# A change to a kernel

A Trainium2 kernel in raw Bass. Each change is traced through the code before it is run; then its result is given, and at the end why.

## The inputs

From the reference program:

~~~python
D_MODEL = 1024
BATCH = 1
SEQ = 1024
DEPTH = 1
DEC_BATCH = 8
DEC_SEQ = 8
PAST_LEN = 1024
PAGE_SIZE = 128
D_RNN = D_MODEL
N_RNN_BLOCKS = 8
RNN_BLOCK = D_RNN // N_RNN_BLOCKS
CONV_W = 4
RG_C = 8.0
N_HEADS = 8
HEAD_DIM = 64
KV_DIM = 2 * HEAD_DIM
D_ATTN = N_HEADS * KV_DIM
D_FF = 3 * D_MODEL
FFN_CONV_W = 3
N_BUCKETS = 32
MAX_DISTANCE = 128
Q_BLOCK = 128
EPS = 1e-6
D_IN = D_RNN + 3 * D_ATTN + 2 * D_MODEL
kernel_name = 'hawk_diffattn_gated_merge_convffn_step'
~~~

The reference program's inputs, by name, type and shape:

~~~text
x_prompt: float32 [1, 1024, 1024]
x_sample: float32 [8, 8, 1024]
cache_k: float32 [1, 80, 128, 8, 128]
cache_v: float32 [1, 80, 128, 8, 128]
page_table: int32 [8, 8]
state_rglru_h: float32 [1, 8, 1024]
state_rglru_conv: float32 [1, 8, 3, 1024]
state_ffn_conv: float32 [1, 8, 2, 6144]
w_in: float32 [1, 1024, 6144]
conv_w: float32 [1, 4, 1024]
conv_b: float32 [1, 1024]
rg_w_a: float32 [1, 8, 128, 128]
rg_b_a: float32 [1, 1024]
rg_w_x: float32 [1, 8, 128, 128]
rg_b_x: float32 [1, 1024]
rg_a_param: float32 [1, 1024]
lambda_q1: float32 [1, 64]
lambda_k1: float32 [1, 64]
lambda_q2: float32 [1, 64]
lambda_k2: float32 [1, 64]
subln_g: float32 [1, 128]
rel_bias: float32 [32, 8]
w_out: float32 [1, 1024, 1024]
norm_attn: float32 [1, 1024]
norm_ffn: float32 [1, 1024]
w_up: float32 [1, 1024, 6144]
ffn_conv_w: float32 [1, 3, 6144]
ffn_conv_b: float32 [1, 6144]
w_down: float32 [1, 3072, 1024]
norm_final: float32 [1024]
~~~

## The kernel

This version passes the check below. Parts that the changes do not touch are left out, as marked.

~~~python
import math
from contextlib import ExitStack, contextmanager
import numpy as np
import concourse.bass as bass
from concourse import mybir
F32 = mybir.dt.float32
F32R = mybir.dt.float32r
I32 = mybir.dt.int32
ALU = mybir.AluOpType
ACT = mybir.ActivationFunctionType
D = 1024
SEQ = 1024
DEC_B, DEC_T = 8, 8
# ... lines 14 to 19 left out
CONV_W = 4
DFF = 3 * D
# ... lines 22 to 29 left out
PROMPT_OF = [384, 384, 256]
# ... lines 31 to 55 left out
def flat(ap):
    names = " ".join(f"d{i}" for i in range(len(ap.shape) - 1))
    return ap.rearrange(f"{names} n -> ({names}) n")
# ... lines 59 to 62 left out
    return bass.AP(tensor=ap.tensor, offset=ap.offset, ap=[[0, parts], [1, n]])
def norm_tiles(nc, sb, sem, name, load, gain, dst_hi, dst_lo, ident, ps, NT=9):
# ... lines 65 to 86 left out
    with nc.Block() as block:
# ... lines 88 to 96 left out
        def _(act):
            act.wait_ge(eps_set, 1)
            def body(ts, sample):
# ... lines 100 to 107 left out
                for u, t in enumerate(ts):
                    for q in range(2):
                        act.wait_ge(t_done, 2 * t + q + 1 + 4)
                        act.activation(
                            dst_hi[:, 4 * q:4 * q + 4, bass.ds(128 * t, n)],
                            ps[:, 2 * u + q, :].rearrange("p (k n) -> p k n", k=4)[:, :, 0:n],
                            ACT.Copy).then_inc(hi_done, 1)
            pairs(act, body)
        @block.vector
        def _(dve):
            dve.memset(eps[:, :], EPS).then_inc(eps_set, 1)
            dve.sem_inc(xn_done, 2)
            dve.sem_inc(lo_done, 4)
# ... lines 121 to 140 left out
        def _(pe):
            pe.sem_inc(t_done, 4)
# ... lines 143 to 154 left out
def setup(nc, sb, sem, ins, c):
# ... lines 156 to 172 left out
    ps = c.ps
# ... lines 174 to 196 left out
    with nc.Block() as block:
        @block.sync
        def _(sp):
            for name in ("conv_w", "conv_b", "rg_b_a", "rg_b_x", "rg_a_param"):
                r, n = ROW[name]
                sp.dma_start(prow[r:r + n, :], flat(ins[name])).then_inc(prm_in, 16)
            r, n = ROW["h0"]
            sp.dma_start(prow[r:r + n, :], flat(ins["state_rglru_h"])).then_inc(prm_in, 16)
            r, n = ROW["conv_state"]
            sp.dma_start(prow[r:r + n, :], flat(ins["state_rglru_conv"])).then_inc(prm_in, 16)
# ... lines 207 to 211 left out
            sp.dma_start(frow[0:FCONV_W, :], flat(ins["ffn_conv_w"])).then_inc(frow_in, 16)
            sp.dma_start(frow[FCONV_W:FCONV_W + 1, :], flat(ins["ffn_conv_b"])).then_inc(frow_in, 16)
            sp.dma_start(frow[FCONV_W + 1:FROW, :], flat(ins["state_ffn_conv"])).then_inc(frow_in, 16)
# ... lines 215 to 229 left out
        def _(pool):
            pool.memset(c.ident[:, :], 0.0).then_inc(id_zero, 1)
# ... lines 232 to 267 left out
            def link(ins_):
                n[0] += 1
                ins_.then_inc(chain, 1)
                dve.wait_ge(chain, n[0])
# ... lines 272 to 321 left out
    ring, tbank = {}, {}
# ... lines 323 to 336 left out
def heads(nc, sb, sem, ins, outs, c):
    ps = c.ps
    ring = [ps[:, 0, :], ps[:, 1, :]]
    S = [ps[:, 2:4, :].rearrange("p a n -> p (a n)"), ps[:, 4:6, :].rearrange("p a n -> p (a n)")]
# ... lines 341 to 383 left out
    tmp8 = sb("tmp8", [128, DEC_B], F32)
    NST = 1 + DEC_B + (CONV_W - 1) * (1 + DEC_B)
    stc = sb("stc", [128, NST], F32)
    st_rows = sb("st_rows", [NST, 128], F32)
# ... lines 388 to 394 left out
    bias_in = sem("bias_in")
# ... lines 396 to 430 left out
    ta_done = sem("ta_done")
    m2_done = sem("m2_done")
# ... lines 433 to 438 stand in the diff
    mg_out = sem("mg_out")
    setup_done = sem("heads_fill")
# ... lines 441 to 456 left out
    with nc.Block() as block:
        @block.sync
        def _(sp):
            k_rows = outs["k_rows_prompt"].rearrange("o b (t p) h n -> p (o b t) h n", p=128)
            v_rows = outs["v_rows_prompt"].rearrange("o b (t p) h n -> p (o b t) h n", p=128)
            k_new = outs["k_rows_sample"].rearrange("o b t h n -> (o b t) h n")
            v_new = outs["v_rows_sample"].rearrange("o b t h n -> (o b t) h n")
            def load_w(f, g):
                col = 128 * f + (COL0[g % 6] + 128 * (g // 6))
                sp.dma_start(w_raw[:, g % 3, :, :], w_in[:, :, bass.ds(col, 128)]).then_inc(raw_in[g % 3], 16)
            def body(f, last):
                sp.wait_ge(ttr_done, prev(f, 16, 15))
                sp.dma_start(bias[:, :], c.bias_tiles_dram[bass.ds(f, 1), :, :]
                             .rearrange("a p n -> p (a n)")).then_inc(bias_in, 16)
                sp.wait_ge(rglo_done, prev(f, 1, 0))
                for i, name in enumerate(("rg_w_a", "rg_w_x")):
                    sp.dma_start(rg_raw[:, i, :], ins[name][0, bass.ds(f, 1), :, :]
                                 .rearrange("a p n -> p (a n)")).then_inc(rg_in, 16)
                m = 0
                for s in TURN:
                    if s[0] == "W":
# ... lines 478 to 481 left out
                    if s[0] == "TR":
# ... lines 483 to 486 left out
                        sp.dma_start(big[:, b0:b0 + nb, bass.ds(f, 1), :].rearrange("p t h n -> p t (h n)"),
                                     rows[:, m % 2, 0:nb, :]).then_inc(rows_out[m % 2], 16)
                        if s[2] == 2:
                            sp.dma_start(new[:, bass.ds(f, 1), :].rearrange("p h n -> p (h n)"),
                                         rows[0:NS, m % 2, 2, :]).then_inc(rows_out[m % 2], 16)
                        m += 1
                    if s[0] == "ST":
                        sp.wait_ge(str_done, now(f, 1, 0))
                        at = 0
                        for name, n in (("rglru_h_prompt", 1), ("rglru_h_sample", DEC_B),
                                        ("rglru_conv_prompt", 3), ("rglru_conv_sample", 3 * DEC_B)):
                            sp.dma_start(flat(outs[name])[:, bass.ds(128 * f, 128)], st_rows[at:at + n, :])\
                              .then_inc(st_out, 16)
# ... lines 500 to 504 left out
            sp.sem_inc(mg_out, 16)
            sp.sem_inc(st_out, 64)
            for u in range(2):
                sp.sem_inc(rows_out[u], 64)
# ... lines 509 to 514 left out
            sp.wait_ge(st_out, 64 * (H + 1))
# ... lines 516 to 518 left out
        def _(act):
            act.sem_inc(whi_done, 6)
            act.sem_inc(rst_done, 4)
            act.wait_ge(setup_done, 2)
            def split_w(f, g, ahead):
# ... lines 524 to 532 left out
                act.activation(w_hi[:, g % 2, :, :], w_raw[:, g % 3, :, :], ACT.Copy).then_inc(whi_done, 1)
            split_w(0, K_, False)
            def body(f, last):
                chain = [0]
                def link(ins_):
                    chain[0] += 1
                    ins_.then_inc(act_chain, 1)
                    act.wait_ge(act_chain, ACT_LINKS * f + chain[0])
                m = 0
                for s in TURN:
                    if s[0] == "W" and not (last and s[1] == K_):
                        split_w(f, s[1], s[1] == K_)
                    elif s[0] == "RW":
                        act.wait_ge(rg_in, 32 * f + 32)
                        act.wait_ge(ring_done, prev(f, NRING, RING[("G", 2, "i")]))
                        act.activation(rg_hi[:, :, :], rg_raw[:, :, :], ACT.Copy).then_inc(rghi_done, 1)
                    elif s[0] == "P":
                        g, cc = s[1:]
                        off, n = CHUNKS[cc]
                        np_ = PROMPT_OF[cc]
# ... lines 553 to 555 left out
                        if g == K_:
                            if cc == 0:
                                act.wait_ge(ttr_done, prev(f, 16, 15))
                            act.activation(k_hi[:, off:off + np_], src[:, 0:np_], ACT.Copy).then_inc(khi_done, 1)
# ... lines 560 to 562 left out
                        elif g == V_:
                            act.wait_ge(t_done, cur(f, NTB, TBANK[("TR", K_, cc + 1)] if cc < 2
                                                    else TBANK[("TR", V_, 0)]))
                            act.activation(kvf[:, (3 + cc) % 2, 0:n], src[:, 0:n], ACT.Copy).then_inc(vf_done, 1)
                            act.wait_ge(vf_done, now(f, 3, cc))
                            act.sem_inc(ring_free[e % 2], 1)
                        elif g == XR:
                            if cc == 0:
                                act.wait_ge(y_done, prev(f, 3, 2))
                                act.wait_ge(st_done, prev(f, 1, 0))
# ... lines 573 to 578 left out
                            act.activation(xe[:, base:base + np_], src[:, 0:np_], ACT.Copy).then_inc(xr_done, 1)
                            act.wait_ge(xr_done, now(f, 3, cc))
                            act.sem_inc(ring_free[e % 2], 1)
                        elif g == GA:
# ... lines 583 to 586 left out
                            act.sem_inc(ring_free[e % 2], 1)
                        elif g == GB:
                            act.activation(gb[:, off:off + n], src[:, 0:n], ACT.Sigmoid).then_inc(gb_done, 1)
                            act.wait_ge(gb_done, now(f, 3, cc))
                            act.sem_inc(ring_free[e % 2], 1)
                        if g == XR:
# ... lines 593 to 595 left out
                            act.activation(xc_hi[:, cc % 2, 0:n], xc[:, cc % 2, 0:n], ACT.Copy).then_inc(xchi_done, 1)
                    elif s[0] == "G":
                        cc = s[1]
                        off, n = CHUNKS[cc]
                        for part, dst, name in (("r", rr, "rg_b_a"), ("i", ii, "rg_b_x")):
# ... lines 601 to 607 left out
                            act.sem_inc(ring_free[e % 2], 1)
# ... lines 609 to 613 left out
                    elif s[0] == "TR":
# ... lines 615 to 621 left out
                        act.activation(rows[:, m % 2, 0:nb, :],
                                       tb[:, 0:128 * nb].rearrange("p (b n) -> p b n", b=nb),
                                       ACT.Copy).then_inc(row_done, 1)
                        if g == V_:
# ... lines 626 to 628 left out
                            act.activation(v_hi[:, b0:b0 + nb, :],
                                           tb[:, 0:128 * nb].rearrange("p (b n) -> p b n", b=nb),
                                           ACT.Copy).then_inc(vhi_done, 1)
                        else:
                            act.wait_ge(row_done, now(f, 6, m))
                            act.sem_inc(t_free, 1)
                        m += 1
                    elif s[0] == "ST":
                        act.wait_ge(t_done, cur(f, NTB, TBANK[s]))
                        act.wait_ge(st_out, 64 * f + 64)
                        act.activation(st_rows[:, :], tb[0:NST, 0:128], ACT.Copy).then_inc(str_done, 1)
                        act.wait_ge(str_done, now(f, 1, 0))
                        act.sem_inc(t_free, 1)
# ... lines 642 to 648 left out
                    elif s[0] == "TW":
# ... lines 650 to 655 left out
                        act.activation(wt_hi[:, 4 * part:4 * part + nb, 128 * (j % 2):128 * (j % 2) + 128],
                                       tb[:, 0:128 * nb].rearrange("p (b n) -> p b n", b=nb),
                                       ACT.Copy).then_inc(wthi_done, 1)
                    elif s[0] == "PV":
# ... lines 660 to 663 left out
                        act.activation(oT[:, :], ob[:, 0:256], ACT.Copy).then_inc(sq_done, 1)
# ... lines 665 to 672 left out
        def _(dve):
            dve.memset(eps[:, :], EPS).then_inc(setup_done, 1)
            dve.memset(xe[:, 0:CONV_W - 1], 0.0).then_inc(setup_done, 1)
            dve.sem_inc(wlo_done, 6)
            dve.sem_inc(rglo_done, 1)
            dve.sem_inc(t_free, NTB)
            dve.sem_inc(ttr_done, 16)
            dve.sem_inc(on_done, 4)
            dve.sem_inc(xclo_done, 3)
            dve.sem_inc(y_done, 3)
            dve.sem_inc(st_done, 1)
            for u in range(2):
                dve.sem_inc(ring_free[u], NRING // 2)
# ... lines 686 to 690 left out
            def body(f, last):
                chain = [0]
                def link(ins_):
                    chain[0] += 1
                    ins_.then_inc(dve_chain, 1)
                    dve.wait_ge(dve_chain, DVE_LINKS * f + chain[0])
                m = 0
                for s in TURN:
                    if s[0] == "W" and not (last and s[1] == K_):
                        split_w(f, s[1], s[1] == K_)
                    elif s[0] == "RW":
# ... lines 702 to 708 left out
                        dve.tensor_copy(xs[:, :, 0:CONV_W - 1], hp[:, r0:r0 + 3 * DEC_B]
                                        .rearrange("p (b t) -> p b t", b=DEC_B)).then_inc(hp_done, 1)
                    elif s[0] == "P" and s[1] in (K_, Q_):
                        g, cc = s[1:]
                        off, n = CHUNKS[cc]
                        np_ = PROMPT_OF[cc]
# ... lines 715 to 741 left out
                        dve.sem_inc(ring_free[e % 2], 1)
                    elif s[0] == "P" and s[1] == XR:
                        cc = s[2]
                        off, n = CHUNKS[cc]
                        np_ = PROMPT_OF[cc]
# ... lines 747 to 770 left out
                    elif s[0] == "G":
                        cc = s[1]
                        off, n = CHUNKS[cc]
                        np_ = PROMPT_OF[cc]
# ... lines 775 to 783 left out
                        if cc == 2:
                            a_s = aa[:, np_:n].rearrange("p (b t) -> p b t", b=DEC_B)[:, :, 0]
                            b_s = ii[:, np_:n].rearrange("p (b t) -> p b t", b=DEC_B)[:, :, 0]
                            h0 = hp[:, ROW["h0"][0]:ROW["h0"][0] + DEC_B]
# ... lines 788 to 794 left out
                        else:
                            link(dve.tensor_copy(stc[:, 0:1], yy[:, np_ - 1:np_]))
                            link(dve.tensor_copy(stc[:, 1:1 + DEC_B], yy[:, np_:n]
                                                 .rearrange("p (b t) -> p b t", b=DEC_B)[:, :, DEC_T - 1]))
                            at = 1 + DEC_B
                            link(dve.tensor_copy(stc[:, at:at + 3], xe[:, SEQ:SEQ + 3]))
                            dve.tensor_copy(stc[:, at + 3:NST].rearrange("p (b t) -> p b t", b=DEC_B),
                                            xs[:, :, DEC_T:DEC_T + 3]).then_inc(st_done, 1)
# ... lines 803 to 805 left out
                    elif s[0] == "TR" and s[1] == V_:
# ... lines 807 to 813 left out
                    elif s[0] == "QK":
# ... lines 815 to 817 left out
                        if j == 0:
                            dve.wait_ge(bias_in, 16 * f + 16)
                        dve.wait_ge(qk_done, now(f, 8, j))
                        if j == 0:
                            dve.wait_ge(t_done, prev(f, NTB, TBANK[("TW", 7, 1)]))
# ... lines 823 to 829 stand in the diff
                                                     accum_out=mx[:, i:i + 1]).then_inc(ttr_done, 1)
                        dve.wait_ge(ttr_done, cur(f, 16, 2 * j + 1))
                        dve.tensor_scalar(nmx[:, :], mx[:, :], -1.0, None, ALU.mult).then_inc(nmx_done, 1)
# ... lines 833 to 839 left out
                    elif s[0] == "TW":
# ... lines 841 to 846 left out
                    elif s[0] == "SS":
# ... lines 848 to 853 left out
                    elif s[0] == "FG":
# ... lines 855 to 859 left out
                        link(dve.tensor_copy(c.gb_new[:, bass.ds(f, 1), :].rearrange("p a n -> p (a n)"),
# ... lines 861 to 865 left out
        def _(pe):
            pe.sem_inc(ring_done, NRING)
            pe.sem_inc(t_done, NTB)
            pe.sem_inc(pv_done, 4)
            def body(f, last):
                for s in TURN:
# ... lines 872 to 883 left out
                    elif s[0] == "G":
# ... lines 885 to 896 left out
                    elif s[0] == "TR":
# ... lines 898 to 904 left out
                        for b, n, _ in blocks_of(cc):
                            last_ = pe.transpose(tb[0:n, b:b + 128], kvf[:, slot, b:b + n], c.ident[:, :])
                        last_.then_inc(t_done, 1)
# ... lines 908 to 914 stand in the diff
                        nk = 256 * (j // 2 + 1)
                        if j == 0:
# ... lines 917 to 927 left out
                    elif s[0] == "TW":
# ... lines 929 to 932 left out
                        for b in range(nb):
                            kb = 4 * part + b
                            last_ = pe.transpose(tb[:, 128 * b:128 * (b + 1)], E[0][:, 128 * kb:128 * (kb + 1)],
                                                 c.ident[:, :])
                        last_.then_inc(t_done, 1)
                    elif s[0] == "PV":
# ... lines 939 to 948 left out
                    elif s[0] == "SS":
# ... lines 950 to 959 left out
def sampled(nc, sb, sem, ins, outs, c):
    ps = c.ps
# ... lines 962 to 966 left out
    ptab = sb("ptab", [1, DEC_B * NPAGES], I32)
# ... lines 968 to 1013 left out
    pt_done = sem("pt_done")
    pthi_done = sem("pthi_done")
    ptlo_done = sem("ptlo_done")
# ... lines 1017 to 1020 left out
    sq_done = sem("s_sq_done")
    ss_done = sem("s_ss_done")
# ... lines 1023 to 1028 stand in the diff
        body(0, 0)
        body(1, 1)
        with eng.Fori(1, 3) as i:
            for u in range(2):
                body(2 * i + u, u)
        for b in range(6, DEC_B + 2):
            body(b, b % 2)
    def has(b, d):
        return not isinstance(b, int) or 0 <= b - d < DEC_B
    with nc.Block() as block:
        @block.sync
        def _(sp):
# ... lines 1041 to 1045 left out
            def page_of(b, n):
                return sp.value_load(ptab[0:1, bass.ds(NPAGES * b + n, 1)], min_val=0,
                                     max_val=ins["cache_k"].shape[1] - 1)
            def load(page, pool, dst, done):
                sp.dma_start(dst, pool[0, bass.ds(page, 1), :, :, :].rearrange("a p h n -> p (a h n)"))\
# ... lines 1051 to 1058 left out
            v_new = outs["v_rows_sample"].rearrange("o b t h n -> (o b t) (h n)")
            def body(b, u):
                if has(b, 1):
# ... lines 1062 to 1071 left out
                    sp.dma_start(vn_raw[:, :], v_new[bass.ds(DEC_T * bv, DEC_T), :]).then_inc(vn_in, 16)
# ... lines 1073 to 1081 left out
        def _(pe):
            def body(b, u):
                for h in range(H + 1):
                    if h < H and has(b, 0):
                        if h == 0:
                            pe.wait_ge(k_in[u], 16 * NPAGES // 2 * (b - u) + 16 * NPAGES)
                        for hf in range(2):
                            if not (isinstance(b, int) and b == 0 and h == 0):
                                pe.wait_ge(ktlo_done, 16 * b + 2 * h + hf - 1)
                            for n in range(4):
                                last = pe.transpose(tb[hf][:, 128 * n:128 * (n + 1)],
                                                    k_raw[:, u, 4 * hf + n, 128 * h:128 * (h + 1)], c.ident[:, :])
# ... lines 1094 to 1105 left out
                                last = pe.matmul(S3[:, cc, :], q[:, 128 * g:128 * (g + 1)], k[:, g % 2, keys],
                                                 start=(g == 0 and x == 0), stop=(g == H - 1 and x == 2))
                        last.then_inc(qkh_done, 1)
# ... lines 1109 to 1115 stand in the diff
                        last.then_inc(ot_done, 1)
                    if h == 5 and has(b, 1):
                        pe.wait_ge(c_done, b)
# ... lines 1119 to 1124 left out
                        pe.matmul(ptn, P[:, PAST:NKEYS], C[:, :], start=True, stop=True,
                                  skip_group_check=True).then_inc(pt_done, 1)
                if has(b, 1):
                    pe.wait_ge(ptlo_done, 2 * b)
# ... lines 1129 to 1145 left out
        def _(act):
            act.wait_ge(s_fill, 4)
            def queries(b):
                for m in range(2):
                    part = slice(64 * m, 64 * m + 64)
                    act.activation(qd_hi[part, :].rearrange("p (h x) -> p h x", h=H)[:, :, 8 * m:8 * m + 8],
                                   c.q_new[part, :, bass.ds(DEC_T * b, DEC_T)], ACT.Copy).then_inc(qdhi_done, 1)
            queries(0)
            def body(b, u):
                for h in range(H):
                    if has(b, 0):
                        for hf in range(2):
# ... lines 1158 to 1160 left out
                            act.activation(kt_hi[:, h % 2, 512 * hf:512 * (hf + 1)], tb[hf], ACT.Copy)\
                               .then_inc(kthi_done, 1)
                        act.activation(kt_hi[:, h % 2, PAST:NKEYS], c.k_new[:, h, bass.ds(DEC_T * b, DEC_T)],
                                       ACT.Copy).then_inc(ktn_hi, 1)
                    if has(b, 1):
# ... lines 1166 to 1168 left out
                        act.activation(v_hi[:, h, :], v_raw[:, h % 2, :], ACT.Copy).then_inc(vhi_done, 1)
                        if h == 0:
                            act.wait_ge(vn_in, 16 * b)
                            act.activation(vn_hi[:, :], vn_raw[:, :], ACT.Copy).then_inc(vnhi_done, 1)
                    if h == 3 and has(b, 2):
                        act.wait_ge(ot_done, b - 1)
                        diag = bass.AP(tensor=pt.tensor, offset=pt.offset, ap=[list(pt.ap[0]), [NS + DEC_T, H], [1, DEC_T]])
                        act.activation(oT[:, :, bass.ds(DEC_T * (b - 2), DEC_T)], diag, ACT.Copy).then_inc(ots_done, 1)
                    if h == 5 and has(b, 1):
                        act.wait_ge(pt_done, b)
                        act.activation(pt_hi[:, 0:NPAGES, :], pt.rearrange("p (n k) -> p n k", n=NPAGES), ACT.Copy)\
                           .then_inc(pthi_done, 1)
                        act.activation(pt_hi[0:DEC_T, NPAGES, :], ptn, ACT.Copy).then_inc(pthi_done, 1)
# ... lines 1182 to 1187 left out
                if has(b, 1):
# ... lines 1189 to 1191 left out
                    act.activation(o2s[:, :], o2, ACT.Copy).then_inc(o2_done, 1)
            all_turns(act, body)
            act.wait_ge(ots_done, DEC_B)
# ... lines 1195 to 1200 left out
        def _(dve):
            n_ = [0]
            def link(ins_):
                n_[0] += 1
                ins_.then_inc(chain, 1)
                dve.wait_ge(chain, n_[0])
# ... lines 1207 to 1213 left out
            dve.sem_inc(s_fill, 1)
            def queries(b):
                for m in range(2):
# ... lines 1217 to 1219 left out
                    dve.tensor_tensor(qd_lo[part, :].rearrange("p (h x) -> p h x", h=H)[view],
                                      c.q_new[part, :, bass.ds(DEC_T * b, DEC_T)],
# ... lines 1222 to 1224 left out
            def body(b, u):
                for h in range(H):
                    if has(b, 0):
# ... lines 1228 to 1233 left out
                        dve.tensor_tensor(kt_lo[:, h % 2, PAST:NKEYS], c.k_new[:, h, bass.ds(DEC_T * b, DEC_T)],
# ... lines 1235 to 1243 left out
                    if h == 5 and has(b, 1):
                        dve.wait_ge(pthi_done, 2 * b)
                        dve.tensor_tensor(pt_lo[:, 0:NPAGES, :], pt.rearrange("p (n k) -> p n k", n=NPAGES),
                                          pt_hi[:, 0:NPAGES, :].bitcast(F32), ALU.subtract).then_inc(ptlo_done, 1)
                        dve.tensor_tensor(pt_lo[0:DEC_T, NPAGES, :], ptn, pt_hi[0:DEC_T, NPAGES, :].bitcast(F32),
                                          ALU.subtract).then_inc(ptlo_done, 1)
                if has(b, 0):
# ... lines 1251 to 1257 stand in the diff
                                             accum_out=mx[:, 0:1]).then_inc(ttr_done, 1)
                    dve.wait_ge(ttr_done, b + 1)
                    dve.tensor_scalar(mx[:, 1:2], mx[:, 0:1], -1.0, None, ALU.mult).then_inc(nmx_done, 1)
# ... lines 1261 to 1271 left out
            n_[0] = 3 + 2 * DEC_B
# ... lines 1273 to 1278 left out
def out_projection(nc, sb, sem, ins, c):
    ps = c.ps
# ... lines 1281 to 1305 left out
    xp, xs = flat(ins["x_prompt"]), flat(ins["x_sample"])
# ... lines 1307 to 1315 left out
    with nc.Block() as block:
        @block.sync
        def _(sp):
# ... lines 1319 to 1325 left out
            def body(t, u):
# ... lines 1327 to 1330 left out
                sp.dma_start(raw[:, u, :, 0:n], merged[:, :, bass.ds(128 * t, n)]).then_inc(raw_in[u], 16)
                src = xs[:, :] if n == NS else xp[bass.ds(128 * t, 128), :]
                sp.dma_start(c.x2[0:n, bass.ds(t, 1), :].rearrange("p a n -> p (a n)"), src).then_inc(x_in[u], 16)
            all_turns(sp, body)
        @block.scalar
        def _(act):
# ... lines 1337 to 1341 left out
            def split(t, u):
# ... lines 1343 to 1345 left out
                act.activation(m_hi[:, u, :, 0:n], raw[:, u, :, 0:n], ACT.Copy).then_inc(hi_done, 1)
            split(0, 0)
            def body(t, u):
                if not (isinstance(t, int) and t > 7):
                    split(t + 1, 1 - u)
                if not (isinstance(t, int) and t == 0):
                    s, v = t - 1, 1 - u
                    for q in range(2):
                        n = NS if isinstance(t, int) and t == 9 else 128
                        act.wait_ge(t_done, 2 * s + q + 5)
                        act.activation(c.h2_hi[:, 4 * q:4 * q + 4, bass.ds(128 * s, n)],
                                       ps[:, 4 + 2 * v + q, :].rearrange("p (k n) -> p k n", k=4)[:, :, 0:n],
                                       ACT.Copy).then_inc(h2hi_done, 1)
# ... lines 1359 to 1369 left out
        def _(dve):
            dve.memset(eps[:, :], EPS).then_inc(eps_set, 1)
            dve.sem_inc(x2_done, 2)
            dve.sem_inc(h2lo_done, 4)
# ... lines 1374 to 1384 left out
            def body(t, u):
# ... lines 1386 to 1397 left out
                if not (isinstance(t, int) and t > 8):
                    n = nrow(t)
                    x2 = c.x2[0:n, bass.ds(t, 1), :].rearrange("p a n -> p (a n)")
# ... lines 1401 to 1411 left out
        def _(pe):
            pe.sem_inc(mm_done, 2)
            pe.sem_inc(t_done, 4)
            def body(t, u):
# ... lines 1416 to 1426 left out
                if not (isinstance(t, int) and t == 0):
# ... lines 1428 to 1431 left out
                    for q in range(2):
                        for k in range(4):
                            last = pe.transpose(ps[:, 4 + 2 * v + q, 128 * k:128 * k + n],
                                                xn[0:n, v, 512 * q + 128 * k:512 * q + 128 * (k + 1)],
                                                c.ident[0:n, 0:n])
                        last.then_inc(t_done, 1)
            all_turns(pe, body)
GF = 3
NG = DFF // 128 // GF
NT = 9
NUP = 6 * GF
def mixer(nc, sb, sem, ins, outs, c):
    ps = c.ps
    raw = sb("f_raw", [128, 3, KT, 128], F32)
# ... lines 1446 to 1451 left out
    gl = sb("gl", [128, NTOK], F32)
    yc = sb("yc", [128, 2, 384], F32)
# ... lines 1454 to 1461 stand in the diff
    prm_done = sem("f_prm_done")
    whi_done = sem("f_whi_done")
    wlo_done = sem("f_wlo_done")
# ... lines 1465 to 1470 left out
    av_done = sem("av_done")
    ahi_done = sem("ahi_done")
# ... lines 1473 to 1480 stand in the diff
    LINKS = c.mixer_links
    w_up = ins["w_up"].rearrange("o (k p) n -> p (o k) n", p=128)
    w_dn = ins["w_down"].rearrange("o (k p) n -> p (o k) n", p=128)
    turn = []
    for j in range(GF):
        for p in range(2):
            for cc in range(3):
                turn.append(("U", j, p, cc))
                if cc == 0:
                    turn.append(("W", 2 * j + p + 1))
                if j == 0 and p == 0 and cc == 1:
                    turn.append(("DN",))
                if j > 0 and p == 0 and cc == 1:
# ... lines 1494 to 1500 stand in the diff
        body(0)
        with eng.Fori(1, NG - 1) as f:
            body(f)
        body(NG - 1)
    def first(f):
        return isinstance(f, int) and f == 0
    def last_(f):
        return isinstance(f, int) and f == NG - 1
    def wait_before(eng, semaphore, f, per, i, back):
        if not (first(f) and i - back < 0):
            eng.wait_ge(semaphore, per * f + i - back + 1)
    with nc.Block() as block:
        @block.sync
        def _(sp):
            sp.dma_start(fprm[:, :, :, :], c.fprm_dram.rearrange("p (a k r) -> p a k r", a=2, r=FROW))\
              .then_inc(prm_in, 16)
            def load(f, r):
                kind, i = raws[r % NRAW]
                f = f + r // NRAW
                if kind == "W":
                    f = f + i // (2 * GF)
                    i = i % (2 * GF)
                    col = 128 * GF * f + (128 * (i // 2) + DFF * (i % 2))
                    sp.dma_start(raw[:, (r + 1) % 3, :, :], w_up[:, :, bass.ds(col, 128)])\
                      .then_inc(raw_in[(r + 1) % 3], 16)
                else:
                    sp.dma_start(raw[:, (r + 1) % 3, :, :].rearrange("p k n -> p (k n)"),
                                 w_dn[:, bass.ds(GF * f + i, 1), :].rearrange("p a n -> p (a n)"))\
                      .then_inc(raw_in[(r + 1) % 3], 16)
# ... lines 1530 to 1537 stand in the diff
                            kind, i = ("W", 0) if r == 0 else raws[r - 1]
                            if kind == "W":
                                sp.wait_ge(wlo_done, 2 * GF * f + i + 1)
                            else:
# ... lines 1542 to 1558 stand in the diff
        def _(pe):
            def down(f):
                pe.wait_ge(alo_done, 3 * GF * (f + 1))
                pe.wait_ge(dlo_done, GF * (f + 1))
                for t in range(NT):
                    n = NS if t == NT - 1 else 128
                    for hf in range(2):
                        e = 2 * t + hf
                        pe.wait_ge(add_done, 2 * NT * f + e + 1)
                        for j in range(GF):
                            for i, (a, w) in enumerate(((a_hi, d_hi), (a_hi, d_lo), (a_lo, d_hi))):
                                l_ = pe.matmul(ps[0:n, 3 + e % 3, :], a[:, j, 128 * t:128 * t + n],
# ... lines 1571 to 1578 stand in the diff
                        off, n = CHUNKS[cc]
                        if cc == 0:
                            pe.wait_ge(wlo_done, 2 * GF * f + 2 * j + p + 1)
                        wait_before(pe, cv_done, f, NUP, e, 3)
                        for k in range(KT):
                            for i, (w, x) in enumerate(((w_hi, c.h2_hi), (w_hi, c.h2_lo), (w_lo, c.h2_hi))):
                                l_ = pe.matmul(ps[:, e % 3, 0:n], w[:, p, k, :], x[:, k, off:off + n],
                                               start=(k == 0 and i == 0), stop=(k == KT - 1 and i == 2))
                        l_.then_inc(up_done, 1)
# ... lines 1588 to 1599 stand in the diff
        def _(act):
            act.wait_ge(prm_in, 16)
            def split_up(f, i, r):
                raw_wait(act, f, r)
                if not (first(f) and i < 2):
# ... lines 1605 to 1617 stand in the diff
                        if j == 0 and not first(f):
                            act.wait_ge(dn_done, 2 * NT * f)
# ... lines 1620 to 1631 stand in the diff
                        act.wait_ge(up_done, NUP * f + e + 1)
                        act.wait_ge(prm_done, 2 * GF * f + 2 * j + p + 1)
                        if not (first(f) and e < 2):
# ... lines 1635 to 1651 left out
                        else:
                            act.wait_ge(av_done, 3 * GF * f + 3 * j + cc + 1)
                            if j == 0 and cc == 0 and not first(f):
                                act.wait_ge(dn_done, 2 * NT * f)
                            act.activation(a_hi[:, j, off:off + n], yc[:, e % 2, 0:n], ACT.Copy)\
# ... lines 1657 to 1662 stand in the diff
            dve.wait_ge(prm_in, 16)
            def add(f):
                for t in range(NT):
# ... lines 1666 to 1676 left out
            def body(f):
                n_ = [0]
                def link(ins_):
                    n_[0] += 1
                    ins_.then_inc(chain, 1)
                    dve.wait_ge(chain, LINKS * f + n_[0])
                e = m = r = 0
                for s in turn:
                    if s[0] == "W":
# ... lines 1686 to 1688 left out
                    elif s[0] == "DW":
# ... lines 1690 to 1694 left out
                    elif s[0] == "DN" and not first(f):
                        add(f - 1)
                    elif s[0] == "U":
                        j, p, cc = s[1:]
                        off, n = CHUNKS[cc]
                        np_ = PROMPT_OF[cc]
# ... lines 1701 to 1703 left out
                        if cc == 0:
                            if not (first(f) and 2 * j + p < 2):
                                dve.wait_ge(y_done, NUP * f + 3 * (2 * j + p - 1))
                            dve.tensor_copy(prm[:, p, :], fprm[:, p, bass.ds(GF * f + j, 1), :]
# ... lines 1708 to 1710 left out
                        link(dve.scalar_tensor_tensor(out=y[:, 1:np_], in0=x[:, 0:np_ - 1], scalar=w[1],
                                                      in1=y[:, 1:np_], op0=ALU.mult, op1=ALU.add))
                        link(dve.scalar_tensor_tensor(out=y[:, 2:np_], in0=x[:, 0:np_ - 2], scalar=w[0],
                                                      in1=y[:, 2:np_], op0=ALU.mult, op1=ALU.add))
# ... lines 1715 to 1720 left out
                        if cc < 2:
                            link(dve.tensor_copy(carry[:, cc % 2, :], x[:, np_ - 2:np_]))
                        else:
                            xs = x[:, np_:n].rearrange("p (b t) -> p b t", b=DEC_B)
                            ys = y[:, np_:n].rearrange("p (b t) -> p b t", b=DEC_B)
                            state = prm[:, p, FCONV_W + 1:FROW].rearrange("p (b t) -> p b t", b=DEC_B)
                            for out_, in_, k in ((ys[:, :, 1:], xs[:, :, 0:DEC_T - 1], 1),
                                                 (ys[:, :, 2:], xs[:, :, 0:DEC_T - 2], 0),
# ... lines 1729 to 1737 stand in the diff
                        dve.sem_inc(cv_done, 1)
                        if p == 1:
                            dve.wait_ge(gl_done, 3 * GF * f + 3 * j + cc + 1)
# ... lines 1741 to 1747 left out
            add(NG - 1)
def final_norm(nc, sb, sem, ins, outs, c):
# ... lines 1750 to 1761 left out
    yp, ys = flat(outs["y_prompt"]), flat(outs["y_sample"])
# ... lines 1763 to 1812 left out
def build(nc, ins, outs):
# ... lines 1814 to 1819 left out
    with ExitStack() as whole:
        def scope(stack):
            return lambda name, shape, dt: stack.enter_context(nc.sbuf_tensor(name, shape, dt))
        @contextmanager
        def semaphores():
            with ExitStack() as stack:
                mine = []
                def sem(name):
                    mine.append(stack.enter_context(nc.semaphore(name)))
                    return mine[-1]
# ... lines 1830 to 1835 left out
        sb = scope(whole)
        c.ps = whole.enter_context(nc.psum_tensor("ps", [128, 8, 512], F32))
        c.ident = sb("ident", [128, 128], F32)
# ... lines 1839 to 1850 left out
        with ExitStack() as part:
# ... lines 1852 to 1859 left out
            with ExitStack() as inner, semaphores() as sem:
                norm_tiles(nc, scope(inner), sem, "n1", load, ins["norm_attn"], c.h_hi, c.h_lo, c.ident, c.ps)
            with ExitStack() as inner, semaphores() as sem:
                heads(nc, scope(inner), sem, ins, outs, c)
        with ExitStack() as part, semaphores() as sem:
            sampled(nc, scope(part), sem, ins, outs, c)
        upto_merge.close()
        with ExitStack() as part:
# ... lines 1868 to 1872 left out
            with ExitStack() as inner, semaphores() as sem:
                mixer(nc, scope(inner), sem, ins, outs, c)
            with ExitStack() as inner, semaphores() as sem:
                final_norm(nc, scope(inner), sem, ins, outs, c)
# ... lines 1877 to 1879 left out
def kernel(**inputs):
# ... lines 1881 to 1883 left out
    arrays, ins, outs = {}, {}, {}
# ... lines 1885 to 1888 left out
    for name, a in arrays.items():
        ins[name[3:]] = nc.dram_tensor(name, a.shape, mybir.dt.from_np(a.dtype), kind="ExternalInput").ap()
    for name, shape in OUTPUTS:
        outs[name] = nc.dram_tensor("out_" + name, shape, F32, kind="ExternalOutput").ap()
# ... lines 1893 to 1895 left out
~~~

## The check

Each version is built for the chip and then run in the instruction-level simulator with its race detector on. The run must end, and the outputs must be finite and agree with the reference within bounds. A version can fail by a data race, a semaphore race, a deadlock, NaN or inf, wrong values, a read of memory that it has not written, or a refusal by the build. The simulator fills memory that was never written with NaN and refuses most reads of bytes that still belong to an earlier tile.

## Change 1, to the kernel above

~~~diff
--- before.py
+++ after.py
@@ -433,6 +433,8 @@
     m_done = sem("m_done")
     y_done = sem("y_done")
     st_done = sem("st_done")
+    pe_settled = sem("pe_settled")
+    dve_settled = sem("dve_settled")
     str_done = sem("str_done")
     st_out = sem("st_out")
     mg_done = sem("mg_done")
@@ -823,7 +825,7 @@
                         else:
                             q = 1 if ("TW", j - 1, 1) in TBANK else 0
                             dve.wait_ge(t_done, cur(f, NTB, TBANK[("TW", j - 1, q)]))
-                        dve.wait_ge(bias_in, 16)
+                        dve.sem_inc(dve_settled, 1)
                         for i in range(2):
                             dve.tensor_tensor_reduce(out=E[i][:, 0:n], in0=S[i][:, 0:n], in1=bias[:, c0:c0 + n],
                                                      scale=1.0, scalar=-3e38, op0=ALU.add, op1=ALU.max,
@@ -908,7 +910,7 @@
                     elif s[0] == "ST":
                         pe.wait_ge(st_done, cur(f, 1, 0))
                         pe.wait_ge(t_free, NTB * f + NTB + TBANK[s])
-                        pe.wait_ge(st_done, 1)
+                        pe.sem_inc(pe_settled, 1)
                         pe.transpose(tb[0:NST, 0:128], stc[:, :], c.ident[:, :]).then_inc(t_done, 1)
                     elif s[0] == "QK":
                         j = s[1]
@@ -1023,6 +1025,8 @@
     rst_done = sem("s_rst_done")
     mgn_done = sem("mgn_done")
     mgn_out = sem("mgn_out")
+    pe_settled = sem("s_pe_settled")
+    dve_settled = sem("s_dve_settled")
     chain = sem("s_chain")
     achain = sem("s_achain")
     def all_turns(eng, body):
@@ -1109,7 +1113,7 @@
                     if h == 3 and has(b, 2):
                         pe.wait_ge(o2_done, b - 1)
                         pe.wait_ge(ptlo_done, 2 * (b - 1))
-                        pe.wait_ge(ptlo_done, 2)
+                        pe.sem_inc(pe_settled, 1)
                         for g in range(H):
                             last = pe.transpose(pt[:, NS * g:NS * (g + 1)], o2s[:, 128 * g:128 * (g + 1)],
                                                 c.ident[0:NS, 0:NS])
@@ -1251,7 +1255,7 @@
                     dve.wait_ge(qkh_done, 8 * b + 8)
                     if has(b, 1):
                         dve.wait_ge(pt_done, b)
-                        dve.wait_ge(pt_done, 1)
+                        dve.sem_inc(dve_settled, 1)
                     dve.tensor_tensor_reduce(out=P[:, :].rearrange("p (a n) -> p a n", a=3), in0=S3,
                                              in1=sbias[:, :].rearrange("p (a n) -> p a n", a=3), scale=1.0,
                                              scalar=-3e38, op0=ALU.add, op1=ALU.max,
@@ -1454,8 +1458,8 @@
     carry = sb("f_carry", [128, 2, 2], F32)
     fprm = sb("fprm", [128, 2, DFF // 128, FROW], F32)
     NST = (FCONV_W - 1) * (1 + DEC_B)
-    stc = sb("f_stc", [128, 2, NST], F32)
-    st_rows = sb("f_st_rows", [NST, 2, 128], F32)
+    stc = sb("f_stc", [128, 2 * GF, NST], F32)
+    st_rows = sb("f_st_rows", [NST, 2, 128 * GF], F32)
     prm = sb("f_prm", [128, 2, FROW], F32)
     raw_in = [sem(f"f_raw_in{u}") for u in range(3)]
     prm_in = sem("f_prm_in")
@@ -1473,8 +1477,10 @@
     alo_done = sem("alo_done")
     stc_done = sem("f_stc_done")
     st_t = sem("f_st_t")
+    pe_settled = sem("f_pe_settled")
+    sp_settled = sem("f_sp_settled")
     str_done = sem("f_str_done")
-    st_out = [sem("f_st_out0"), sem("f_st_out1")]
+    st_out = sem("f_st_out")
     dn_done = sem("dn_done")
     add_done = sem("add_done")
     chain = sem("f_chain")
@@ -1494,7 +1500,6 @@
                     turn.append(("DW", j - 1))
                 if j == GF - 1 and p == 1 and cc == 1:
                     turn.append(("DW", GF - 1))
-            turn.append(("ST", j, p))
     raws = [s for s in turn if s[0] in ("W", "DW")]
     NRAW = len(raws)
     def all_turns(eng, body):
@@ -1530,8 +1535,17 @@
             sp.dma_start(raw[:, 0, :, :], w_up[:, :, 0:128]).then_inc(raw_in[0], 16)
             load(0, 0)
             load(0, 1)
+            def store_states(f):
+                sp.wait_ge(str_done, f + 1)
+                sp.sem_inc(sp_settled, 1)
+                for p in range(2):
+                    col = 128 * GF * f + DFF * p
+                    sp.dma_start(flat(outs["ffn_conv_prompt"])[:, bass.ds(col, 128 * GF)],
+                                 st_rows[0:2, p, :]).then_inc(st_out, 16)
+                    sp.dma_start(flat(outs["ffn_conv_sample"])[:, bass.ds(col, 128 * GF)],
+                                 st_rows[2:NST, p, :]).then_inc(st_out, 16)
             def body(f):
-                m = r = 0
+                r = 0
                 for s in turn:
                     if s[0] in ("W", "DW"):
                         if not (last_(f) and (r + 2 >= NRAW or raws[r + 2] == ("W", 2 * GF))):
@@ -1542,17 +1556,11 @@
                                 sp.wait_ge(dlo_done, GF * f + i + 1)
                             load(f, r + 2)
                         r += 1
-                    if s[0] == "ST":
-                        sp.wait_ge(str_done, 2 * GF * f + m + 1)
-                        col = 128 * GF * f + (128 * s[1] + DFF * s[2])
-                        sp.dma_start(flat(outs["ffn_conv_prompt"])[:, bass.ds(col, 128)],
-                                     st_rows[0:2, m % 2, :]).then_inc(st_out[m % 2], 16)
-                        sp.dma_start(flat(outs["ffn_conv_sample"])[:, bass.ds(col, 128)],
-                                     st_rows[2:NST, m % 2, :]).then_inc(st_out[m % 2], 16)
-                        m += 1
+                    if s[0] == "DN" and not first(f):
+                        store_states(f - 1)
             all_turns(sp, body)
-            for u in range(2):
-                sp.wait_ge(st_out[u], 32 * GF * NG)
+            store_states(NG - 1)
+            sp.wait_ge(st_out, 64 * NG)
         def raw_wait(eng, f, r):
             eng.wait_ge(raw_in[(r + 1) % 3], 16 * (NRAW // 3) * f + 16 * ((r + 1) // 3) + 16)
         @block.tensor
@@ -1571,8 +1579,16 @@
                                                w[:, j, 512 * hf:512 * (hf + 1)],
                                                start=(j == 0 and i == 0), stop=(j == GF - 1 and i == 2))
                         l_.then_inc(dn_done, 1)
+                pe.wait_ge(stc_done, 2 * GF * (f + 1))
+                if not first(f):
+                    pe.wait_ge(str_done, f)
+                pe.sem_inc(pe_settled, 1)
+                for i in range(2 * GF):
+                    l_ = pe.transpose(ps[0:NST, 6 + i % 2, 128 * (i // 2):128 * (i // 2 + 1)], stc[:, i, :],
+                                      c.ident[:, :])
+                l_.then_inc(st_t, 1)
             def body(f):
-                e = m = 0
+                e = 0
                 for s in turn:
                     if s[0] == "U":
                         j, p, cc = s[1:]
@@ -1588,12 +1604,6 @@
                         e += 1
                     elif s[0] == "DN" and not first(f):
                         down(f - 1)
-                    elif s[0] == "ST":
-                        pe.wait_ge(stc_done, 2 * GF * f + m + 1)
-                        wait_before(pe, str_done, f, 2 * GF, m, 1)
-                        pe.wait_ge(stc_done, 1)
-                        pe.transpose(ps[0:NST, 6, 0:128], stc[:, m % 2, :], c.ident[:, :]).then_inc(st_t, 1)
-                        m += 1
             all_turns(pe, body)
             down(NG - 1)
         @block.scalar
@@ -1605,13 +1615,20 @@
                     act.wait_ge(up_done, NUP * f + 3 * (i - 1))
                 act.activation(w_hi[:, i % 2, :, :], raw[:, (r + 1) % 3, :, :], ACT.Copy).then_inc(whi_done, 1)
             split_up(0, 0, -1)
+            def state_rows(f):
+                act.wait_ge(st_t, f + 1)
+                if not first(f):
+                    act.wait_ge(st_out, 64 * f)
+                act.activation(st_rows[:, :, :], ps[0:NST, 6:8, 0:128 * GF], ACT.Copy).then_inc(str_done, 1)
             def body(f):
-                e = m = r = 0
+                e = r = 0
                 for s in turn:
                     if s[0] == "W":
                         if not (s[1] == 2 * GF and last_(f)):
                             split_up(f, s[1], r)
                         r += 1
+                    elif s[0] == "DN" and not first(f):
+                        state_rows(f - 1)
                     elif s[0] == "DW":
                         j = s[1]
                         raw_wait(act, f, r)
@@ -1620,12 +1637,6 @@
                         act.activation(d_hi[:, j, :], raw[:, (r + 1) % 3, :, :].rearrange("p k n -> p (k n)"),
                                        ACT.Copy).then_inc(dhi_done, 1)
                         r += 1
-                    elif s[0] == "ST":
-                        act.wait_ge(st_t, 2 * GF * f + m + 1)
-                        if not (first(f) and m < 2):
-                            act.wait_ge(st_out[m % 2], 32 * (GF * f + m // 2))
-                        act.activation(st_rows[:, m % 2, :], ps[0:NST, 6, 0:128], ACT.Copy).then_inc(str_done, 1)
-                        m += 1
                     elif s[0] == "U":
                         j, p, cc = s[1:]
                         off, n = CHUNKS[cc]
@@ -1657,6 +1668,7 @@
                                .then_inc(ahi_done, 1)
                         e += 1
             all_turns(act, body)
+            state_rows(NG - 1)
         @block.vector
         def _(dve):
             dve.sem_inc(add_done, 3)
@@ -1729,9 +1741,10 @@
                                                  (ys[:, :, 0:2], state, 0), (ys[:, :, 0:1], state[:, :, 1:2], 1)):
                                 link(dve.scalar_tensor_tensor(out=out_, in0=in_, scalar=w[k], in1=out_,
                                                               op0=ALU.mult, op1=ALU.add))
-                            wait_before(dve, st_t, f, 2 * GF, 2 * j + p, 2)
-                            link(dve.tensor_copy(stc[:, m % 2, 0:2], x[:, np_ - 2:np_]))
-                            dve.tensor_copy(stc[:, m % 2, 2:NST].rearrange("p (b t) -> p b t", b=DEC_B),
+                            if m == 0 and not first(f):
+                                dve.wait_ge(st_t, f)
+                            link(dve.tensor_copy(stc[:, m, 0:2], x[:, np_ - 2:np_]))
+                            dve.tensor_copy(stc[:, m, 2:NST].rearrange("p (b t) -> p b t", b=DEC_B),
                                             xs[:, :, DEC_T - 2:DEC_T]).then_inc(stc_done, 1)
                             dve.wait_ge(stc_done, 2 * GF * f + m + 1)
                             m += 1
~~~

### Trace

1. The hunks in diff order.
 - Heads: semaphores `pe_settled` and `dve_settled` added. In QK, `dve.wait_ge(bias_in, 16)` becomes `dve.sem_inc(dve_settled, 1)`. In ST, `pe.wait_ge(st_done, 1)` becomes `pe.sem_inc(pe_settled, 1)`.
 - Sampled: the same pair added. `pe.wait_ge(ptlo_done, 2)` and `dve.wait_ge(pt_done, 1)` become increments.
 - Mixer buffers: `stc` goes from 2 to 6 slots and `st_rows` from [18, 2, 128] to [18, 2, 384]. `st_out` becomes one semaphore, and `pe_settled`/`sp_settled` are added.
 - Mixer turn: `("ST", j, p)` is removed.
 - SP: `store_states(f)` runs at DN and at the end.
 - PE: six transposes into banks 6 and 7 run at the end of `down`.
 - ACT: `state_rows(f)` runs at DN and at the end.
 - DVE: `stc[:, m, ...]` is written, with one `st_t` wait per turn.

2. Does any dropped wait in heads or sampled carry an order? In heads QK, `bias_in` is waited at `16 * f + 16` for j = 0, on the same queue and before every later j, so the 16 adds nothing. In ST, `cur(f, 1, 0)` on `st_done` stands in front; DVE presets that count with 1, so a bare 1 was weak already. In sampled, `ptlo_done` at `2 * (b - 1)` with b at least 2 is at least 2, and `pt_done` at `b` with b at least 1 is at least 1. All four removed waits are implied by the wait that remains.

3. Can the new increments race or be met wrongly? Nothing waits on a `settled` semaphore, so no wait can be met by different increments. Increments left unwaited at the end of a block already occur: `add_done` is raised to 3 + 2 * NT * NG, while PE waits only three behind. An increment from the sequencer is not by itself a completion signal, by the PSUM page of the Trainium skill; none of the new ones is used as one. The data orders come from the waits ahead of it, and those stay.

4. Constants: GF = 3, NG = 24 / 3 = 8, NST = 2 * 9 = 18, six states per turn. DVE's m runs 0 to 5 in the order (j, p), so m = 2j + p. PE writes slot i to bank 6 + i % 2 = 6 + p at column 128 * (i // 2) = 128j. ACT copies `ps[0:NST, 6:8, 0:384]` into `st_rows[18, 2, 384]`. SP stores row block p at column `384f + DFF * p`. State (j, p) therefore lands at 384f + 128j + DFF * p, which is the old `128 * GF * f + (128 * s[1] + DFF * s[2])`. Rows 0:2 go to the prompt output and 2:18 to the sample output, as before.

5. Are the operands legal? Each transpose reads [128, 18] from SBUF and writes [18, 128] fp32 inside one bank. 384 columns are 1536 B of a 2048 B bank. A clear of `has_written` bits by a later transpose clears bits and not data, so the three column blocks survive side by side. The ACT read spans two banks; the advanced-details page of the Trainium skill allows several PSUM banks in one instruction. Up matmuls use banks `e % 3` and down matmuls `3 + e % 3`, so 6 and 7 are free of these. Every byte ACT reads is written: 6 blocks of [18, 128] are exactly 2 * 384 columns.

6. `stc` in turn 0: no wait; DVE fills slots 0 to 5 and `stc_done` reaches 6. In turn 1 PE runs `down(0)`, which waits `stc_done >= 6`, transposes, and `l_.then_inc(st_t, 1)` gives 1. The increment sits on the last of six; matmuls complete in program order by the TensorE page of the Trainium skill, so the earlier five are covered. DVE at U(0, 0, 2) of turn 1 waits `st_t >= 1` before slot 0 is rewritten, and slots 1 to 5 follow on that queue. In turn 4 the numbers are `stc_done >= 24`, then `st_t` 4. At the end, `down(7)` waits 48, which turn 7 provides. Could `stc_done` go past 6(f + 1) before PE looks? No: DVE stops at m = 0 of the next turn for `st_t`.

7. Banks 6 and 7: `down(f)` waits `str_done >= f`, and `state_rows(f - 1)` raises it to f, so the previous read is complete before any new write. ACT waits `st_t >= f + 1` before reading. No collision is open.

8. `st_rows`: `state_rows(f)` waits `st_out >= 64 * f`. Four DMAs of 16 make 64 per turn, and those of turn f start only after `str_done >= f + 1`, hence after this copy. The count is exactly 64f when the wait passes, so increments of a later group cannot fill it. The caution about DMAs sharing a semaphore is met, because the wait asks for the full total. The last wait is 64 * 8 = 512.

9. First loop trip: `first(f - 1)` is false for the loop expression, so at f = 1 PE waits `str_done >= 0` and ACT waits `st_out >= 0`. Is that a fault? Both are satisfied at once by a non-negative count, and nothing needs to precede the first write of banks or rows.

10. Deadlock at DN of turn f. The turn begins U000, W1, U001, DN.
 - PE in `down(f - 1)` needs `alo_done` and `dlo_done` of turn f - 1, `add_done` from DVE, `stc_done` of f - 1, and `str_done >= f - 1`, raised by ACT at DN of turn f - 1.
 - DVE reaches `add(f - 1)` before its new `st_t` wait at U002, so PE's bank supply continues. The body of `add` is partly left out, and unchanged.
 - ACT stops at DN for `st_t >= f`. Everything it owes ahead of that point is W1, U000 and U001; DVE's U002 and W2 come after `add`, so `add` is not held by a later ACT item.
 - SP stops for `str_done >= f`. It has already issued loads through r = 2 of this turn, and the last DW of turn f - 1 lies earlier still, so PE's down weights do not depend on it.
 The order PE, then ACT, then SP has no return edge. The tails repeat it: `down(7)`, `state_rows(7)`, `store_states(7)`, with DVE in `add(NG - 1)`.

11. Do left counters break? `m` is dropped on PE, ACT and SP, where only ST used it; DVE keeps `e = m = r = 0`. The links per state on DVE stay one for the prompt copy, so `LINKS` is unaffected. `raws` filters W and DW only, so NRAW is the same.

12. Space: growth is 288 B for `stc` and 2048 B for `st_rows`, 2336 B per partition. The full total includes lines left out, so it cannot be formed. Printed sizes and the operand shapes of `w`, `a`, `d`, `h2` and `x2` give about 201,300 B against about 208 KiB, leaving room for that growth.

13. Weighing: no fault was met first or otherwise. The riskiest new access is the ACT read of banks 6 and 7 together with their reuse by the next turn's six transposes. It is closed by `pe.wait_ge(str_done, f)` on one side and `act.wait_ge(st_t, f + 1)` on the other. The residual doubt is unseen SBUF use and the zero-valued waits. The forecast is a pass.

Verdict before the run: it passes the check (chance of passing: 87 in 100).

### Result

The version failed with a data race.

~~~text
RaceCondition: Single-core race (core 0)
WRITE(f_raw) without proper synchronization with prior op WRITE(f_raw) that updates f_raw_in0 to 64, but this WRITE only waited on f_raw_in0 >= 48. Both are SDMA packets (numbered per (queue, engine) ring, over the whole run, in the order their producers registered them): prior is packets on HWDGE queue of SP (qSPDynamicHW) engines 0,1,2,3,4,5,6,7,8,9,10,11,12,13,14,15 (#386 on engine 0); current is packets on HWDGE queue of SP (qSPDynamicHW) engines 0,1,2,3,4,5,6,7,8,9,10,11,12,13,14,15 (#389 on engine 0): same ring (engine 0), but no packet from #386 up to (not including) #389 carries DMB or [cut]
Prior Instruction I-9860 :  SP DMACopy wait:S[f_wlo_done]>=6 out=[dt.float32@f_raw_set:[[3072, 128], [1, 1024]]] in=[dt.float32@in_w_down_set+262144:[[1024, 128], [1, 1024]]] queue=qSPDynamicHW mode=Copy oob_is_err=True cce_op=AluOpType.bypass single_packet=False ant_dge_precooked=True  update:S[f_raw_in0]+=16
Current Instruction I-9881 :  SP DMACopy out=[dt.float32@f_raw_set:[[3072, 128], [128, 8], [1, 128]], R64[SP_bcreg0_lo:SP_bcreg0_hi]] in=[dt.float32@in_w_up_set:R[SP_tmp_9879][[6144, 128], [786432, 8], [1, 128]], R64[SP_bcreg0_lo:SP_bcreg0_hi]] queue=qSPDynamicHW mode=Copy oob_is_err=True cce_op=AluOpType.bypass single_packet=False ant_dge_precooked=True  update:S[f_raw_in0]+=16
~~~

## Trying a fix

The message pairs two loads into `raw` slot 0: the prior is `w_down` block 2, ("DW", 2) of turn 0 at r = 8, raising `f_raw_in0` to 64; the current is raw 2 of turn 1, a `w_up` load behind knowledge of only 48. Its tail is cut. With NRAW = 9, `load(f, 2)` at r = 0 reuses the slot of the previous turn's raw 8, yet SP waits for ("W", 0), whose tile was raw 7 in slot 2. Formerly SP's last `str_done` wait, through the last state, ordered it behind that DW split. Removing `turn.append(("ST", j, p))` exposed the wrong wait. A repair must supply `dlo_done >= GF * f` for turns after the first; the SP choice is the direct place. Other r values already name their occupant.

~~~diff
--- before.py
+++ after.py
@@ -1550,5 +1550,7 @@
                     if s[0] in ("W", "DW"):
                         if not (last_(f) and (r + 2 >= NRAW or raws[r + 2] == ("W", 2 * GF))):
-                            kind, i = ("W", 0) if r == 0 else raws[r - 1]
+                            kind, i = raws[r - 1]
+                            if r == 0:
+                                kind, i = ("W", 0) if first(f) else ("DW", -1)
                             if kind == "W":
                                 sp.wait_ge(wlo_done, 2 * GF * f + i + 1)
~~~

At r = 0 of a later turn, i = -1 makes the wait `dlo_done >= GF * f`, the third DW split of the previous turn. That split likely follows ACT's `raw_wait` for 64 and both reads. Its load was issued at r = 6, so no cycle appears; raw 7 is still guarded at r = 8. The risk left is a second order once lent by ST, or a fault in the untested state path. Chance of passing: 86 in 100.

The patched version passed the check.

The pass confirms the missing order; the patched version was not run on a chip. The patch cures the fault and keeps the change; the wait for W6 that it replaces at r = 0 still stands at r = 8 of the turn before. "A repair must supply `dlo_done >= GF * f`" is too strong: `wlo_done >= 2 * GF * f + 2` comes later on DVE and would also order it. DVE's split lines were guessed at, as "likely" says.

## Why change 1 failed

The rule that decides the case: a load may overwrite a slot only behind the last readers of the tile the slot holds, and a count from another slot's tile proves this only where it is ordered after those readers. `raw[:, (r + 1) % 3, :, :]` gives the slot, and the r = 0 guard named its neighbour.

Before the change, SP's `sp.wait_ge(str_done, 2 * GF * f + m + 1)` for the last ST protected the load; `store_states(f - 1)` at DN comes after it.

On a chip the values could come out wrong: the Trainium skill's DMA page says DMAs on one queue are not ordered, and W3 can also land before DW2 is read.

The trace in hindsight. The gap lies beside step 11. Its sentence "`raws` filters W and DW only, so NRAW is the same" is true, but the step stops there and does not ask whether the load guards needed a wait of the removed ST. No step listed the waits that went with the SP ST block or ran the r = 0 load of turn 1.

Step 10 touched the place: "It has already issued loads through r = 2 of this turn". It used that only to rule out a deadlock and did not ask what freed slot 0. The patched version changes just that guard. Step 13 is wrong where it names the ACT read of banks 6 and 7 as the riskiest access and leaves only SBUF use and the zero-valued waits in doubt: the open access was SP's load into slot 0.

Step 12 gives "about 201,300 B" without a sum on the page, after saying the total cannot be formed. The counts of `stc_done`, `st_t`, `str_done` and `st_out` in steps 6 to 8 recount correctly.

To carry over. When a change removes or moves a block that held a wait on a load queue, take each later load on that queue, name the last occupant of its slot across the turn boundary, and check that a remaining wait covers that occupant's readers.
